# A change to a kernel

A Trainium2 kernel in Tile. Each change is traced through the code before it is run; then its result is given, and at the end why.

## The reference

~~~python
import numpy as np
def setup_inputs():
    batch, seq_len, in_dim, out_dim = 16, 2048, 256, 256
    rank = 16
    return {
        "x": np.random.randn(batch, seq_len, in_dim).astype(np.float32),
        "W": np.random.randn(in_dim, out_dim).astype(np.float32) * 0.02,
        "lora_A": np.random.randn(in_dim, rank).astype(np.float32) * 0.02,
        "lora_B": np.random.randn(rank, out_dim).astype(np.float32) * 0.02,
        "lora_E": np.random.randn(rank).astype(np.float32),
        "scale": np.float32(1.0),
    }
def reference(x: np.ndarray, W: np.ndarray, lora_A: np.ndarray, lora_B: np.ndarray,
              lora_E: np.ndarray, scale: float) -> np.ndarray:
    batch, seq_len, in_dim = x.shape
    out_dim = W.shape[1]
    x_flat = x.reshape(-1, in_dim)
    y = x_flat @ W
    lora_out = x_flat @ lora_A
    lora_out = lora_out * lora_E
    lora_out = lora_out @ lora_B
    y = y + scale * lora_out
    return y.reshape(batch, seq_len, out_dim).astype(np.float32)
import numpy as _np_drawn
_drawn = setup_inputs
def setup_inputs():
    _np_drawn.random.seed(8457646)
    return _drawn()
~~~

## The kernel

This version passes the check below.

~~~python
from contextlib import ExitStack
import concourse.bass as bass
import concourse.tile as tile
from concourse import bass_utils, mybir
from concourse.masks import make_identity
from concourse._compat import with_exitstack
PLAN = [16] + [32] * 7 + [16]
ROWS, SLOTS = 32, 6
LEAD = 6
AFTER = {2: [6, 7, 8]}
CG = 2
@with_exitstack
def kernel_body(
    ctx: ExitStack,
    tc: tile.TileContext,
    x: bass.AP,
    W: bass.AP,
    lora_A: bass.AP,
    lora_B: bass.AP,
    lora_E: bass.AP,
    scale: bass.AP,
    out: bass.AP,
):
    nc = tc.nc
    P = 128
    FP32 = mybir.dt.float32
    BF16 = mybir.dt.bfloat16
    x_flat = x.flatten_outer_dims()
    out_flat = out.flatten_outer_dims()
    N, K = x_flat.shape
    M = out_flat.shape[1]
    R = lora_B.shape[0]
    KC = K // P
    assert K == M and sum(PLAN) * P == N
    const = ctx.enter_context(tc.tile_pool(name="const", bufs=1))
    slots = ctx.enter_context(tc.tile_pool(name="slots", bufs=SLOTS))
    xTpool = ctx.enter_context(tc.tile_pool(name="xTpool", bufs=4))
    ps_setup = ctx.enter_context(tc.tile_pool(name="ps_setup", bufs=1, space=bass.MemoryType.PSUM))
    ps_xT = ctx.enter_context(tc.tile_pool(name="ps_xT", bufs=3, space=bass.MemoryType.PSUM))
    ps_y = ctx.enter_context(tc.tile_pool(name="ps_y", bufs=3, space=bass.MemoryType.PSUM))
    ctx.enter_context(tc.manual_schedule())
    starts = [sum(PLAN[:i]) * P for i in range(len(PLAN))]
    def rows_of(flat, i):
        b, r0 = PLAN[i], starts[i]
        return flat[r0:r0 + b * P, :].rearrange("(p b) k -> p b k", b=b)
    held = []
    def load(i):
        t = slots.tile([P, ROWS, K], FP32, name="xy")
        nc.sync.dma_start(out=t[:, :PLAN[i], :], in_=rows_of(x_flat, i))
        held.append(t)
    def store(i):
        nc.sync.dma_start(out=rows_of(out_flat, i), in_=held[i][:, :PLAN[i], :])
    w_sb = const.tile([P, KC, M], FP32)
    nc.sync.dma_start(out=w_sb, in_=W.rearrange("(c p) m -> p c m", p=P))
    a_sb = const.tile([P, KC, R], FP32)
    nc.scalar.dma_start(out=a_sb, in_=lora_A.rearrange("(c p) r -> p c r", p=P))
    b_sb = const.tile([R, M], FP32)
    nc.scalar.dma_start(out=b_sb, in_=lora_B)
    e_sb = const.tile([R, 1], FP32)
    nc.scalar.dma_start(out=e_sb, in_=lora_E[:, None])
    for i in range(LEAD):
        load(i)
    ident = const.tile([P, P], FP32)
    make_identity(nc, ident)
    b_bf = const.tile([R, M], BF16)
    nc.vector.tensor_copy(out=b_bf, in_=b_sb)
    ps_at = ps_setup.tile([R, KC, P], FP32, name="ps_at")
    for c in range(KC):
        nc.tensor.transpose(ps_at[:, c, :], a_sb[:, c, :], ident)
    ate = const.tile([R, KC, P], BF16)
    nc.vector.tensor_scalar(
        out=ate,
        in0=ps_at,
        scalar1=e_sb,
        scalar2=float(scale),
        op0=mybir.AluOpType.mult,
        op1=mybir.AluOpType.mult,
    )
    ps_aeb = ps_setup.tile([P, KC, M], FP32, name="ps_aeb")
    for c in range(KC):
        nc.tensor.matmul(ps_aeb[:, c, :], ate[:, c, :], b_bf, start=True, stop=True)
    weff = const.tile([P, KC, M], BF16)
    nc.vector.tensor_add(out=weff, in0=w_sb, in1=ps_aeb)
    groups = [(i, g) for i, b in enumerate(PLAN) for g in range(b // CG)]
    def transposed(i, g):
        psum_xt = ps_xT.tile([P, CG, KC, P], FP32, name="psum_xt")
        for j in range(CG):
            for c in range(KC):
                nc.tensor.transpose(
                    psum_xt[:, j, c, :],
                    held[i][:, g * CG + j, c * P:(c + 1) * P],
                    ident,
                )
        xt = xTpool.tile([P, CG, KC, P], BF16, name="xt")
        nc.vector.tensor_copy(out=xt, in_=psum_xt)
        return xt
    ready = transposed(*groups[0])
    for n, (i, g) in enumerate(groups):
        xt = ready
        if n + 1 < len(groups):
            ready = transposed(*groups[n + 1])
        psum_y = ps_y.tile([P, CG, M], FP32, name="psum_y")
        for j in range(CG):
            for c in range(KC):
                nc.tensor.matmul(
                    psum_y[:, j, :],
                    xt[:, j, c, :],
                    weff[:, c, :],
                    start=(c == 0),
                    stop=(c == KC - 1),
                )
        nc.scalar.copy(out=held[i][:, g * CG:(g + 1) * CG, :], in_=psum_y)
        if (g + 1) * CG == PLAN[i]:
            store(i)
            for later in AFTER.get(i, []):
                load(later)
_INS = ['x', 'W', 'lora_A', 'lora_B', 'lora_E', 'scale']
_OUTS = [((16, 2048, 256), 'float32')]
_NUMBERS = {'scale': 1.0}
def kernel(**inputs):
    import numpy as _np
    import concourse.bacc as _bacc
    import concourse.tile as _tile
    from concourse import mybir as _mybir
    from concourse.bass_utils import run_bass_kernel_spmd as _run
    nc = _bacc.Bacc("TRN2", target_bir_lowering=False, num_devices=1)
    arrays, args = {}, []
    for name in _INS:
        if name in _NUMBERS:
            args.append(_NUMBERS[name])
            continue
        a = _np.ascontiguousarray(inputs[name])
        if a.dtype.kind in "iu":
            a = a.astype(_np.int64)
        arrays[f"in_{name}_dram"] = a
        args.append(nc.dram_tensor(f"in_{name}_dram", a.shape, _mybir.dt.from_np(a.dtype), kind="ExternalInput").ap())
    for i, (shape, dtype) in enumerate(_OUTS):
        dt = _mybir.dt.from_np(_np.dtype(dtype))
        args.append(nc.dram_tensor(f"out_{i}_dram", shape, dt, kind="ExternalOutput").ap())
    with _tile.TileContext(nc) as tc:
        kernel_body(tc, *args)
    r = _run(nc, [arrays], core_ids=[0])
    got = tuple(r.results[0][f"out_{i}_dram"] for i in range(len(_OUTS)))
    return got[0]
~~~

## The check

Each version is built for the chip and then run in the instruction-level simulator with its race detector on. The run must end, and the outputs must be finite and agree with the reference within bounds. A version can fail by a data race, a semaphore race, a deadlock, NaN or inf, wrong values, a read of memory that it has not written, or a refusal by the build. The simulator fills memory that was never written with NaN and refuses most reads of bytes that still belong to an earlier tile. Tile gives a tile its slot at its first write; tiles of one tag take their slots in the order in which the code first writes them, while other ready work may be reordered; a deadlock over slots is found when the kernel is built.

## Change 1, to the kernel above

~~~diff
--- before.py
+++ after.py
@@ -1,30 +1,24 @@
-from contextlib import ExitStack
 import concourse.bass as bass
 import concourse.tile as tile
-from concourse import bass_utils, mybir
-from concourse.masks import make_identity
-from concourse._compat import with_exitstack
+from concourse import mybir
 PLAN = [16] + [32] * 7 + [16]
 ROWS, SLOTS = 32, 6
 LEAD = 6
 AFTER = {2: [6, 7, 8]}
 CG = 2
-@with_exitstack
-def kernel_body(
-    ctx: ExitStack,
-    tc: tile.TileContext,
-    x: bass.AP,
-    W: bass.AP,
-    lora_A: bass.AP,
-    lora_B: bass.AP,
-    lora_E: bass.AP,
-    scale: bass.AP,
-    out: bass.AP,
-):
+P = 128
+FP32 = mybir.dt.float32
+BF16 = mybir.dt.bfloat16
+class Count:
+    def __init__(self, nc, name):
+        self.sem = nc.alloc_semaphore(name)
+        self.total = 0
+    def by(self, ins, n=1):
+        self.total += n
+        ins.then_inc(self.sem, n)
+        return self.total
+def kernel_body(tc, x, W, lora_A, lora_B, lora_E, scale, out):
     nc = tc.nc
-    P = 128
-    FP32 = mybir.dt.float32
-    BF16 = mybir.dt.bfloat16
     x_flat = x.flatten_outer_dims()
     out_flat = out.flatten_outer_dims()
     N, K = x_flat.shape
@@ -32,88 +26,118 @@
     R = lora_B.shape[0]
     KC = K // P
     assert K == M and sum(PLAN) * P == N
-    const = ctx.enter_context(tc.tile_pool(name="const", bufs=1))
-    slots = ctx.enter_context(tc.tile_pool(name="slots", bufs=SLOTS))
-    xTpool = ctx.enter_context(tc.tile_pool(name="xTpool", bufs=4))
-    ps_setup = ctx.enter_context(tc.tile_pool(name="ps_setup", bufs=1, space=bass.MemoryType.PSUM))
-    ps_xT = ctx.enter_context(tc.tile_pool(name="ps_xT", bufs=3, space=bass.MemoryType.PSUM))
-    ps_y = ctx.enter_context(tc.tile_pool(name="ps_y", bufs=3, space=bass.MemoryType.PSUM))
-    ctx.enter_context(tc.manual_schedule())
     starts = [sum(PLAN[:i]) * P for i in range(len(PLAN))]
     def rows_of(flat, i):
         b, r0 = PLAN[i], starts[i]
         return flat[r0:r0 + b * P, :].rearrange("(p b) k -> p b k", b=b)
-    held = []
+    def sbuf(name, shape, dt):
+        return nc.alloc_sbuf_tensor(name, shape, dt).ap()
+    def psum(name, shape):
+        return nc.alloc_psum_tensor(name, shape, FP32).ap()
+    slots = [sbuf(f"xy{s}", [P, ROWS, K], FP32) for s in range(SLOTS)]
+    w_sb = sbuf("w_sb", [P, KC, M], FP32)
+    a_sb = sbuf("a_sb", [P, KC, R], FP32)
+    b_sb = sbuf("b_sb", [R, M], FP32)
+    e_sb = sbuf("e_sb", [R, 1], FP32)
+    b_bf = sbuf("b_bf", [R, M], BF16)
+    ate = sbuf("ate", [R, KC, P], BF16)
+    weff = sbuf("weff", [P, KC, M], BF16)
+    ident = sbuf("ident", [P, P], FP32)
+    xt = [sbuf(f"xt{k}", [P, CG, KC, P], BF16) for k in range(4)]
+    ps_at = psum("ps_at", [R, KC, P])
+    ps_aeb = psum("ps_aeb", [P, KC, M])
+    ps_xt = [psum(f"psum_xt{k}", [P, CG, KC, P]) for k in range(3)]
+    ps_y = [psum(f"psum_y{k}", [P, CG, M]) for k in range(3)]
+    s_w, s_a, s_b, s_e = (Count(nc, f"s_{k}") for k in "wabe")
+    s_ld = [Count(nc, f"s_ld{i}") for i in range(len(PLAN))]
+    s_st = [Count(nc, f"s_st{i}") for i in range(len(PLAN))]
+    s_id, s_set, s_v, s_t, s_m, s_y = (
+        Count(nc, k) for k in ("s_id", "s_set", "s_v", "s_t", "s_m", "s_y"))
+    def slot(i):
+        return slots[i % SLOTS][:, :PLAN[i], :]
     def load(i):
-        t = slots.tile([P, ROWS, K], FP32, name="xy")
-        nc.sync.dma_start(out=t[:, :PLAN[i], :], in_=rows_of(x_flat, i))
-        held.append(t)
+        s_ld[i].by(nc.sync.dma_start(out=slot(i), in_=rows_of(x_flat, i)), 16)
     def store(i):
-        nc.sync.dma_start(out=rows_of(out_flat, i), in_=held[i][:, :PLAN[i], :])
-    w_sb = const.tile([P, KC, M], FP32)
-    nc.sync.dma_start(out=w_sb, in_=W.rearrange("(c p) m -> p c m", p=P))
-    a_sb = const.tile([P, KC, R], FP32)
-    nc.scalar.dma_start(out=a_sb, in_=lora_A.rearrange("(c p) r -> p c r", p=P))
-    b_sb = const.tile([R, M], FP32)
-    nc.scalar.dma_start(out=b_sb, in_=lora_B)
-    e_sb = const.tile([R, 1], FP32)
-    nc.scalar.dma_start(out=e_sb, in_=lora_E[:, None])
-    for i in range(LEAD):
-        load(i)
-    ident = const.tile([P, P], FP32)
-    make_identity(nc, ident)
-    b_bf = const.tile([R, M], BF16)
-    nc.vector.tensor_copy(out=b_bf, in_=b_sb)
-    ps_at = ps_setup.tile([R, KC, P], FP32, name="ps_at")
+        s_st[i].by(nc.sync.dma_start(out=rows_of(out_flat, i), in_=slot(i)), 16)
+    def spent(engine, count):
+        engine.wait_ge(count.sem, count.total).then_inc(count.sem, -count.total)
+    with tc.tile_critical(no_gpsimd_drain=True):
+        s_w.by(nc.sync.dma_start(out=w_sb, in_=W.rearrange("(c p) m -> p c m", p=P)), 16)
+        for i in range(LEAD):
+            load(i)
+    with tc.tile_critical(no_gpsimd_drain=True):
+        s_a.by(nc.scalar.dma_start(out=a_sb, in_=lora_A.rearrange("(c p) r -> p c r", p=P)), 16)
+        s_b.by(nc.scalar.dma_start(out=b_sb, in_=lora_B), 16)
+        s_e.by(nc.scalar.dma_start(out=e_sb, in_=lora_E[:, None]), 16)
+    tc.close()
+    tc.compile()
+    s_id.by(nc.gpsimd.memset(ident, 0.0))
+    nc.gpsimd.wait_ge(s_id.sem, 1)
+    s_id.by(nc.gpsimd.affine_select(
+        out=ident, in_=ident, compare_op=mybir.AluOpType.not_equal, fill=1.0, base=0,
+        pattern=[[-1, P]], channel_multiplier=1))
+    nc.vector.wait_ge(s_b.sem, 16)
+    s_v.by(nc.vector.tensor_copy(out=b_bf, in_=b_sb))
+    nc.tensor.wait_ge(s_a.sem, 16)
+    nc.tensor.wait_ge(s_id.sem, 2)
     for c in range(KC):
-        nc.tensor.transpose(ps_at[:, c, :], a_sb[:, c, :], ident)
-    ate = const.tile([R, KC, P], BF16)
-    nc.vector.tensor_scalar(
-        out=ate,
-        in0=ps_at,
-        scalar1=e_sb,
-        scalar2=float(scale),
-        op0=mybir.AluOpType.mult,
-        op1=mybir.AluOpType.mult,
-    )
-    ps_aeb = ps_setup.tile([P, KC, M], FP32, name="ps_aeb")
+        at_done = nc.tensor.transpose(ps_at[:, c, :], a_sb[:, c, :], ident)
+    s_set.by(at_done)
+    nc.vector.wait_ge(s_e.sem, 16)
+    nc.vector.wait_ge(s_set.sem, 1)
+    s_v.by(nc.vector.tensor_scalar(
+        out=ate, in0=ps_at, scalar1=e_sb, scalar2=float(scale),
+        op0=mybir.AluOpType.mult, op1=mybir.AluOpType.mult))
+    nc.tensor.wait_ge(s_v.sem, 2)
     for c in range(KC):
-        nc.tensor.matmul(ps_aeb[:, c, :], ate[:, c, :], b_bf, start=True, stop=True)
-    weff = const.tile([P, KC, M], BF16)
-    nc.vector.tensor_add(out=weff, in0=w_sb, in1=ps_aeb)
+        aeb_done = nc.tensor.matmul(ps_aeb[:, c, :], ate[:, c, :], b_bf, start=True, stop=True)
+    s_set.by(aeb_done)
+    nc.vector.wait_ge(s_w.sem, 16)
+    nc.vector.wait_ge(s_set.sem, 2)
+    ready0 = s_v.by(nc.vector.tensor_add(out=weff, in0=w_sb, in1=ps_aeb))
     groups = [(i, g) for i, b in enumerate(PLAN) for g in range(b // CG)]
-    def transposed(i, g):
-        psum_xt = ps_xT.tile([P, CG, KC, P], FP32, name="psum_xt")
+    def transposed(n):
+        i, g = groups[n]
+        if g == 0:
+            nc.tensor.wait_ge(s_ld[i].sem, 16)
         for j in range(CG):
             for c in range(KC):
-                nc.tensor.transpose(
-                    psum_xt[:, j, c, :],
-                    held[i][:, g * CG + j, c * P:(c + 1) * P],
-                    ident,
-                )
-        xt = xTpool.tile([P, CG, KC, P], BF16, name="xt")
-        nc.vector.tensor_copy(out=xt, in_=psum_xt)
-        return xt
-    ready = transposed(*groups[0])
+                done = nc.tensor.transpose(
+                    ps_xt[n % 3][:, j, c, :],
+                    slot(i)[:, g * CG + j, c * P:(c + 1) * P],
+                    ident)
+        s_t.by(done)
+        nc.vector.wait_ge(s_t.sem, n + 1)
+        if n >= 4:
+            nc.vector.wait_ge(s_m.sem, n - 3)
+        s_v.by(nc.vector.tensor_copy(out=xt[n % 4], in_=ps_xt[n % 3]))
+    transposed(0)
     for n, (i, g) in enumerate(groups):
-        xt = ready
         if n + 1 < len(groups):
-            ready = transposed(*groups[n + 1])
-        psum_y = ps_y.tile([P, CG, M], FP32, name="psum_y")
+            transposed(n + 1)
+        nc.tensor.wait_ge(s_v.sem, ready0 + n + 1)
+        if n >= 3:
+            nc.tensor.wait_ge(s_y.sem, n - 2)
         for j in range(CG):
             for c in range(KC):
-                nc.tensor.matmul(
-                    psum_y[:, j, :],
-                    xt[:, j, c, :],
-                    weff[:, c, :],
-                    start=(c == 0),
-                    stop=(c == KC - 1),
-                )
-        nc.scalar.copy(out=held[i][:, g * CG:(g + 1) * CG, :], in_=psum_y)
+                done = nc.tensor.matmul(
+                    ps_y[n % 3][:, j, :], xt[n % 4][:, j, c, :], weff[:, c, :],
+                    start=(c == 0), stop=(c == KC - 1))
+        s_m.by(done)
+        nc.scalar.wait_ge(s_m.sem, n + 1)
+        s_y.by(nc.scalar.copy(out=slot(i)[:, g * CG:(g + 1) * CG, :], in_=ps_y[n % 3]))
         if (g + 1) * CG == PLAN[i]:
+            nc.sync.wait_ge(s_y.sem, n + 1)
             store(i)
             for later in AFTER.get(i, []):
+                nc.sync.wait_ge(s_st[later - SLOTS].sem, 16)
                 load(later)
+    for count in [s_a, s_id, s_v, s_y] + s_ld:
+        spent(nc.tensor, count)
+    for count in [s_b, s_e, s_w, s_set, s_t, s_m]:
+        spent(nc.vector, count)
+    for count in s_st:
+        spent(nc.sync, count)
 _INS = ['x', 'W', 'lora_A', 'lora_B', 'lora_E', 'scale']
 _OUTS = [((16, 2048, 256), 'float32')]
 _NUMBERS = {'scale': 1.0}
~~~

### Trace

1. Hunks in order.
   - Header: the imports of `make_identity` and the exit stack go; `P`, `FP32`, `BF16` become module names; `Count` wraps a semaphore and a running total.
   - Allocation: pools and `manual_schedule` go. Fixed buffers replace them: `slots` (6), `xt` (4), `ps_xt` (3), `ps_y` (3), `ps_at`, `ps_aeb`, constants.
   - Semaphores: `s_w, s_a, s_b, s_e`, nine `s_ld`, nine `s_st`, and `s_id, s_set, s_v, s_t, s_m, s_y`.
   - Loads: two critical sections, then `tc.close()` and `tc.compile()`; all later instructions carry hand waits.
   - Setup: identity by `memset` and `affine_select`; waits around `b_bf`, `ate`, `ps_aeb`, `weff`.
   - Loop: `transposed(n)` and the matmul part index buffers modulo 3 and 4.
   - Tail: `spent` waits for a total and subtracts it, on tensor, vector or sync.

2. Space. SBUF per partition: slots 6 × 32768 = 196608; `w_sb` 2048, `a_sb` 128, `b_sb` 1024, `e_sb` 4, `b_bf` 512, `ate` 512, `weff` 1024, `ident` 512, `xt` 4096. The sum is 206468 bytes against about 212992, a margin of 6524. PSUM: `ps_at` needs 1024 bytes and seven others 2048 each, eight banks if each starts a bank. The allocator's padding is not in the printed lines. Semaphores number 4 + 18 + 6 = 28.

3. Setup counts. Is each constant written before it is read? `s_id` goes 1 after the memset, gpsimd waits for 1, and `affine_select` makes it 2; tensor waits for 2 and for `s_a` 16. `b_bf` waits for `s_b` 16 and makes `s_v` 1. The second `ps_at` transpose makes `s_set` 1; vector waits for it and `s_e` 16, then `ate` makes `s_v` 2. Tensor waits for `s_v` 2 before reading `ate` and `b_bf`. The second matmul makes `s_set` 2, vector waits for it and `s_w` 16, and `weff` makes `s_v` 3, so `ready0` = 3. The operands stay on legal engines: gpsimd touches only SBUF, and `tensor_add` has one PSUM input. One increment on the last tensor instruction covers the earlier ones, since the Trainium skill's TensorE page states that matmuls complete in program order.

4. The transpose side. There are 256 / 2 = 128 groups. Copy n raises `s_v` to n + 4. Could transpose n + 1 overwrite `ps_xt` before copy n − 2 has read it? At trip n the tensor queue has already passed `wait_ge(s_v.sem, ready0 + n)` from trip n − 1, so copies 0 to n − 1 are done. At n = 2, transpose 3 reuses bank 0 after `s_v` reached 5, copies 0 and 1 done. At n = 126, transpose 127 reuses the bank of 124, with copies to 125 done. The three banks are guarded.

5. `xt` and `ps_y`. Vector copy 4 waits for `s_m` ≥ 1, the matmuls of group 0, before rewriting `xt[0]`; copy 127 waits for 124, the matmuls of group 123. Matmul n waits for `s_v` ≥ 4 + n, which includes its own copy. Matmul 3 waits for `s_y` ≥ 1, so scalar has emptied `ps_y[0]`; matmul 127 waits for 125, copy 124. Both rotations hold.

6. Slots. `PLAN[0]` has 8 groups, `PLAN[1]` to `PLAN[7]` 16 each, `PLAN[8]` 8. Scalar copy n writes over x after `s_m` ≥ n + 1, which follows the transposes of group n on the tensor queue. The store of slab 0 waits for `s_y` 8, slab 1 for 24, slab 2 for 40, slab 8 for 128. After store 2, sync waits for `s_st[0]`, `s_st[1]`, `s_st[2]` at 16 before loads 6, 7, 8 into slots 0, 1, 2. Each load has its own semaphore, so no two transfers fill one count, a hazard the Trainium skill's DMA page warns of. The slot reuse is ordered.

7. The tail, one semaphore at a time: who waits, and who clears?
   - `s_a`, `s_v`, `s_ld`: only tensor waits and tensor clears.
   - `s_id`: gpsimd's wait for 1 precedes the increment to 2, and the clear needs 2.
   - `s_b`, `s_e`, `s_w`, `s_set`, `s_t`: only vector waits and clears. `s_st`: sync does both.
   - `s_m`: vector waits at `n - 3`, but scalar also waits, `nc.scalar.wait_ge(s_m.sem, n + 1)`; vector clears.
   - `s_y`: tensor waits at `n - 2`, but sync waits too, `nc.sync.wait_ge(s_y.sem, n + 1)`; tensor clears.

8. `s_m` at the end. Its total is 128. The last scalar wait is `s_m` ≥ 128, for copy 127. Vector's tail is `wait_ge(s_m.sem, 128)` with an increment of −128. Does anything make vector wait for scalar first? Its tail waits are `s_b, s_e, s_w, s_set, s_t, s_m`, none raised by scalar's copies; `s_y` is never waited on by vector. So once matmul 127 raises `s_m` to 128, vector may take it to 0 before scalar's wait passes. Scalar, busy with copy 126, would then find 0 and never go on. The clear is unordered with that wait.

9. `s_y` at the end. The last sync wait is for 128, before `store(8)`. Tensor's tail waits for `s_y` 128 and subtracts 128. Tensor waits for no `s_st` count, so no edge runs from sync's wait to the clear. Sync may well be held earlier in its stream, and the store of slab 8 could then wait on a cleared count. This is a second instance of the same fault.

10. Weighing. Data accesses in steps 3 to 6 are all ordered by counts. The fault certain on every schedule is the missing order between the clears of `s_m` and `s_y` and waits on other engines. A hang would be only one possible outcome of it, while a race detector can be expected to report the unordered clear whatever the timing. PSUM padding in the allocator is the smaller doubt. The forecast is a semaphore race.

Verdict before the run: it fails with a semaphore race (chance of passing: 8 in 100).

### Result

The version failed with a semaphore race.

~~~text
SemaphoreRace: DVE (I-2103) decrements semaphore 126:s_m from 128 to 0 and is not ordered after Activation (I-2059)'s wait for it >= 126, which this update can make false again: on hardware the wait may pass before that, after it, or never.
~~~

## Trying a fix

Steps 7 and 8 found this fault, and step 9 its twin on `s_y`. DVE's I-2103 is the `spent` clear of `s_m` from 128 to 0; Activation's I-2059, waiting for 126, is scalar's wait at n = 125.

~~~diff
--- before.py
+++ after.py
@@ -133,9 +133,9 @@
                 nc.sync.wait_ge(s_st[later - SLOTS].sem, 16)
                 load(later)
-    for count in [s_a, s_id, s_v, s_y] + s_ld:
+    for count in [s_a, s_id, s_v] + s_ld:
         spent(nc.tensor, count)
-    for count in [s_b, s_e, s_w, s_set, s_t, s_m]:
+    for count in [s_b, s_e, s_w, s_set, s_t]:
         spent(nc.vector, count)
-    for count in s_st:
+    for count in [s_m, s_y] + s_st:
         spent(nc.sync, count)
 _INS = ['x', 'W', 'lora_A', 'lora_B', 'lora_E', 'scale']
~~~

Sync clears both counts after its wait for `s_y` 128. Scalar's last increment follows its `s_m` waits; vector's last `s_m` wait and tensor's last `s_y` wait precede matmul 127, which that copy awaits. All waits on both counts therefore precede the clears. Totals and buffers are unchanged, and no engine waits for sync's clears, so no cycle arises. The other clears look ordered; a hidden fault in the tail is the remaining risk. Chance of passing: 90 in 100.

The patched version passed the check.

The run confirms that the patched version ends without a race and with right values; it was not run on a chip. The patch cures the fault and keeps all of the change. It gives up only the earlier clears: that of `s_m` now waits for the last copy, that of `s_y` for sync's last wait. No run tested the move of `s_y` alone, so its need rests on the code. The printed code shows no further place to mend.

## Why change 1 failed

A decrement must be ordered after every wait that it can make false again, on whichever engine the wait stands. Reaching the total orders the clear after the increments, not after every wait on another engine. The rule comes from the race detector's message. Before the change these lines held no hand-written semaphores: Tile generated them.

A chip can hang on this: the Trainium skill's overview has engines run in parallel, synchronized only through semaphores, so scalar can meet 0 and wait for ever.

The trace in hindsight. The forecast of a semaphore race was right, and step 8 decided it. Step 8 argued from the last scalar wait; the two scalar waits before it lack the order as well, and the message names the first of the three.

Step 9's second fault, on `s_y`, follows from the code, but no message names it. The patched version lacks it: sync clears `s_y` behind its own waits, and tensor's last wait, for 125, precedes the matmul that leads to 128.

Step 2's doubt over allocator padding did not come true: the patch leaves the buffers alone, and the patched version passes.

To carry over. Where a hand-written semaphore is counted down, list every engine that waits on it, and check that the decrement is ordered after each wait that it can make false again, not merely after the last increment.
